# A change to a kernel

A Trainium2 kernel in raw Bass. Each change is traced through the code before it is run; then its result is given, and at the end why.

## The inputs

From the reference program:

~~~python
D_MODEL = 1024
BATCH = 1
SEQ = 256
DEPTH = 2
N_A_LAYERS = DEPTH // 2
N_B_LAYERS = DEPTH - N_A_LAYERS
N_SUBLAYERS = 3
GLA_HEADS = 4
GLA_DK = D_MODEL // 2 // GLA_HEADS
GLA_DV = D_MODEL // GLA_HEADS
GLA_GATE_RANK = 16
GLA_TAU = 16.0
GLA_CHUNK = 64
MLA_HEADS = 8
QK_NOPE = 128
QK_ROPE = 64
V_HEAD = 128
KV_LORA = 256
Q_LORA = 384
ROPE_THETA = 10000.0
Q_BLOCK = 128
D_FF = 2816
EPS = 1e-6
MAX_POS_OFFSET = 1024
N_MIXERS = 2
N_CONV_LAYERS = (DEPTH + N_MIXERS - 1) // N_MIXERS
N_ATTN_LAYERS = DEPTH // N_MIXERS
CONV_WIDTH = 3
ATT_HEADS = 8
ATT_HEAD_DIM = D_MODEL // (2 * ATT_HEADS)
PEER_HEADS = 8
PEER_KEYS = 128
PEER_N_EXPERTS = PEER_KEYS * PEER_KEYS
PEER_TOPK = 16
PEER_QK_DIM = 256
PEER_HALF = PEER_QK_DIM // 2
PEER_CHUNK = 128
DEEPNORM_ALPHA = (2.0 * DEPTH) ** 0.25
DEEPNORM_BETA = (8.0 * DEPTH) ** -0.25
LN_EPS = 1e-5
_drawn_inputs = setup_inputs
def setup_inputs(seed=0):
    out = dict(first_inputs(seed))
    for name, value in second_inputs(seed + 1).items():
        if name != "x":
            out[name + "_2"] = value
    return out
def setup_inputs(seed=0):
    import zlib
    import numpy as np
    out = dict(_drawn_inputs(seed))
    spreads = {}
    factors = {'kv_cond_b': 6.726, 'mla_g_q': 3.668, 'attn_subln_g_2': 22.784}
    for name, (base, spread) in spreads.items():
        noise = np.random.default_rng([zlib.crc32(name.encode()), seed]).standard_normal(out[name].shape)
        drawn = base * np.exp(spread * noise) if base else spread * noise
        out[name] = __import__('jax').numpy.asarray(drawn.astype(out[name].dtype))
    for name, factor in factors.items():
        out[name] = (out[name] * factor).astype(out[name].dtype)
    return out
~~~

## The kernel

This version passes the check below. Parts that the changes do not touch are left out, as marked.

~~~python
from contextlib import ExitStack
import numpy as np
import concourse.bass as bass
from concourse import mybir
F32 = mybir.dt.float32
I32 = mybir.dt.int32
U32 = mybir.dt.uint32
ALU = mybir.AluOpType
ACT = mybir.ActivationFunctionType
AX = mybir.AxisListType.X
P = 128
T = 256
TB = T // P
# ... lines 14 to 26 left out
NSLOT = PH * PK
# ... lines 28 to 34 left out
PAIRS = 8
GROUP = 2
STEPS = NSLOT // GROUP
# ... lines 38 to 74 left out
def _program(nc, ctx, a, out, stages):
# ... lines 76 to 88 left out
    ident = sb("ident", [P, P])
# ... lines 90 to 159 left out
    p_dots, p_gel = small[:, 64:64 + PAIRS], small[:, 80:80 + PAIRS]
    p_w = small[:, 112:112 + PAIRS]
    p_diag = sb("p_diag", [P, PAIRS, P])
# ... lines 163 to 172 left out
    s_g = gout[:].rearrange("p (b n) -> p b n", b=TB)
# ... lines 174 to 176 left out
    far_acc = p_diag[:].rearrange("p s t -> p (s t)").rearrange("p (r n) -> p r n", r=2)
# ... lines 178 to 233 left out
    pair_loaded = [sem(f"pair_loaded{i}") for i in range(PAIRS)]
    dot_done = sem("dot_done")
    v_used = sem("v_used")
    w_ready = sem("w_ready")
    gelu_ready = sem("gelu_ready")
    diag_ready = sem("diag_ready")
# ... lines 240 to 321 left out
    def mod_source(st):
# ... lines 323 to 329 left out
        i, m = divmod(n - 7, 2)
# ... lines 331 to 366 left out
    def far_source(r):
        m, j = divmod(r, 6)
        return a["ada_w_2"][1, m].rearrange("(p k) n -> p k n", p=P)[:, :, HALF * j:HALF * (j + 1)]
    def far_row(r):
        m, j = divmod(r, 6)
# ... lines 372 to 378 left out
    def norm_rows(eng, n, landed):
        i, m = divmod(n - 7, 2)
# ... lines 381 to 400 left out
    def _(sp):
# ... lines 402 to 446 left out
        def chunk(b, c):
            n = CHUNKS * b + c
            if n >= 2:
                bb, cc = divmod(n - 2, CHUNKS)
# ... lines 451 to 475 left out
    def pool_gathers(pool):
        rows = a["peer_uv_2"].rearrange("l e n -> (l e) n")
        for n in range(4 * NSLOT):
            if n % 32 == 0:
                pool.wait_ge(idx_ready, n // 32 + 1)
            if n < PAIRS and n % 2 == 0:
                pool.wait_ge(a_full, LAST_QUERY[n // 2] + 1)
            if n >= PAIRS:
                pool.wait_ge(v_used, n - PAIRS + 1)
            c = n % (TB * NSLOT)
            pool.indirect_dma_start(
                out=pair(n % PAIRS), out_offset=None, in_=rows,
                in_offset=bass.IndirectOffsetOnAxis(ap=s_idx[:, c:c + 1], axis=0),
            ).then_inc(pair_loaded[n % PAIRS], 16)
    @block.gpsimd
    def _(pool):
# ... lines 492 to 500 left out
        link(pool.memset(ident[:], 0.0))
# ... lines 502 to 504 left out
        link(pool.affine_select(out=ident[:], in_=ident[:], compare_op=ALU.not_equal, fill=1.0, base=0,
# ... lines 506 to 554 left out
    def _(pe):
# ... lines 556 to 603 left out
        def turn_block(u, b):
            pe.wait_ge(h_ready, t_h.next())
            for g in range(2):
                ps = open_unit(u)
                for j in range(4):
                    ins = pe.transpose(ps[:, j * P:(j + 1) * P], h[:, b, (4 * g + j) * P:(4 * g + j + 1) * P],
                                       ident[:])
# ... lines 611 to 703 left out
        def gla(st):
# ... lines 705 to 747 left out
            for b in range(TB):
                ps = open_unit(u)
                for hh in range(GH):
                    ins = pe.transpose(ps[:, hh * P:(hh + 1) * P], g_eu[:, hh, b * P:(b + 1) * P], ident[:])
# ... lines 752 to 761 left out
            for n in range(NCH - 1):
                b, c = divmod(n, 2)
# ... lines 764 to 793 left out
        def kv(st):
# ... lines 795 to 801 left out
            for b in range(TB):
# ... lines 803 to 805 left out
                for j in range(2):
                    pe.transpose(ps[:, j * P:(j + 1) * P], kv_c[:, b, j * P:(j + 1) * P], ident[:])
                pe.transpose(ps[:, 2 * P:3 * P], kv_r[:, b, :], ident[:]).then_inc(unit_full, 1)
# ... lines 809 to 816 left out
        def mla(st):
# ... lines 818 to 825 left out
            for b in range(TB):
                pe.wait_ge(yT_ready, t_turned.next())
                ps = open_unit(u)
                for j in range(3):
                    ins = pe.transpose(ps[:, j * P:(j + 1) * P], m_c[:, b, j * P:(j + 1) * P], ident[:])
# ... lines 831 to 839 left out
            for b in range(TB):
                pe.wait_ge(yT_ready, t_turned.next())
                ps = open_unit(u)
                for j in range(4):
                    ins = pe.transpose(ps[:, j * P:(j + 1) * P], m_qr[:, b, j * P:(j + 1) * P], ident[:])
# ... lines 845 to 858 left out
            def turn(u, s, b):
                pe.wait_ge(att_ready, t_att.next())
                ps = open_unit(u)
                for hh in range(2):
                    for kb in range(b + 1):
                        ins = pe.transpose(ps[:, (2 * hh + kb) * P:(2 * hh + kb + 1) * P],
                                           m_p[:, s % 2, hh, kb * P:(kb + 1) * P], ident[:])
# ... lines 866 to 886 left out
        def conv(st):
# ... lines 888 to 890 left out
            pe.transpose(ps[:, 0:24], cw24[:], ident[0:24, 0:24]).then_inc(unit_full, 1)
# ... lines 892 to 896 left out
            have(u - 1)
            u = block_by_weights(u, slot(i, KD, HALF), 1)
            hook(st, 0, 6)
            for j in range(1, 6):
                arrived(i + j)
                u = by_weights(u, slot(i + j, KD, HALF), hT, KD, 4)
                hook(st, j, 6)
            pe.wait_ge(yT_ready, t_turned.next())
            project(st, i + 6, c_gc, KD, 6)
        a_units, d_units = Turn(), Turn()
        def open_a():
            if a_units.n >= 2:
                pe.wait_ge(a_stored, a_units.n - 1)
            return psW[a_units.n % 2]
        def have_a(n):
            pe.wait_ge(a_stored, n)
        def pause(clock, step):
            while clock.n < step:
                clock.next()
                yield
        def turn_a(src, b):
            pe.wait_ge(h_ready, t_h.next())
            for g in range(2):
                ps = open_a()
                for j in range(4):
                    ins = pe.transpose(ps[:, j * P:(j + 1) * P], src[:, b, (4 * g + j) * P:(4 * g + j + 1) * P], ident[:])
                ins.then_inc(a_full, 1)
                a_units.next()
            return a_units.n
        def keys_a():
            ps = open_a()
            for j in range(2):
                ins = pe.transpose(ps[:, j * P:(j + 1) * P], t_sk[:, j, :], ident[:])
            ins.then_inc(a_full, 1)
            a_units.next()
        def scores_a(buf, queries):
            have_a(queries)
            ps = open_a()
            for j in range(4):
                ins = pe.matmul(ps[:, j * P:(j + 1) * P], t_qT[:, buf, j, :], t_skT[:, j % 2, :], start=True, stop=True)
            ins.then_inc(a_full, 1)
            a_units.next()
        def rows(phase, g):
            b = phase % TB
            for i in range(GROUP * g, GROUP * g + GROUP):
                n = phase * NSLOT + i
                pe.wait_ge(diag_ready, n + 1)
                for f in range(2):
                    ins = pe.matmul(psF[:, b, f * HALF:(f + 1) * HALF], p_diag[:, n % PAIRS, :],
                                    row_v(n % PAIRS)[:, f * HALF:(f + 1) * HALF],
                                    start=(i == 0), stop=(i == NSLOT - 1), skip_group_check=True)
                ins.then_inc(v_used, 1)
        def first_queries():
            turned, asked = [0, 0], {}
            def turn(b):
                turned[b] = turn_a(h, b)
            def query(j, b):
                if b == 0:
                    arrived(peer8.w + j)
                have_a(turned[b])
                w = slot(peer8.w + j, KD, HALF)
                ps = open_a()
                for t in range(4):
                    for k in range(KD):
                        ins = pe.matmul(ps[:, t * P:(t + 1) * P], w[:, k, t * P:(t + 1) * P],
                                        hT[:, k, b * P:(b + 1) * P], start=(k == 0), stop=(k == KD - 1))
                ins.then_inc(a_full, 1)
                asked[j, b] = a_units.next()
            def scores(j, b):
                scores_a(b, asked[j, b])
                assert a_units.n == SCORE_UNIT[b][j] + 1
            pe.wait_ge(unit_stored, peer8.u)
            turn(0)
            pe.wait_ge(keys_loaded, 16)
            keys_a()
            query(0, 0)
            scores(0, 0)
            turn(1)
            query(0, 1)
            query(1, 0)
# ... lines 977 to 989 stand in the diff
            yield
            scores(3, 0)
            yield
            scores(3, 1)
            assert a_units.n == FIRST_UNITS
        def attend(b):
            clock = Turn()
            base = FIRST_UNITS + BLOCK_UNITS * b
            n = (b + 1) * P
            def chunk(c):
                i = CHUNKS * b + c
                pe.wait_ge(chunk_loaded[i % 2], 16 * (i // 2 + 1))
                return mring[:, i % 2].rearrange("p k n -> p (k n)")
            def by_features(c):
                w = chunk(c).rearrange("p (k n) -> p k n", k=KD)
                have_a(turned)
                ps = open_a()
                for t in range(2):
                    for k in range(KD):
                        ins = pe.matmul(ps[:, t * P:(t + 1) * P], w[:, k, t * P:(t + 1) * P],
                                        hT[:, k, b * P:(b + 1) * P], start=(k == 0), stop=(k == KD - 1))
                ins.then_inc(a_full, 1)
                assert a_units.n == base + CHUNK_UNIT[c]
                return a_units.next()
            def value(j):
                w = chunk(j).rearrange("p (k n) -> p k n", k=KD)
                have_a(turned)
                ps = open_a()
                for k in range(KD):
                    ins = pe.matmul(ps[:, 0:256], hT[:, k, b * P:(b + 1) * P], w[:, k, :],
                                    start=(k == 0), stop=(k == KD - 1))
                ins.then_inc(a_full, 1)
                assert a_units.n == base + CHUNK_UNIT[j]
                a_units.next()
            def score(j):
                have_a(base + CHUNK_UNIT[5 + 2 * j] + 1)
                if d_units.n:
                    pe.wait_ge(d_stored, d_units.n)
                for hh in range(2):
                    for part, ps in enumerate((psW[2], psM)):
                        r = slice(part * ADH, (part + 1) * ADH)
                        ins = pe.matmul(ps[:, hh * T:hh * T + n], t_q[r, 2 * j + hh, :], t_k[r, 2 * j + hh, 0:n],
                                        start=True, stop=True)
                        if hh:
                            ins.then_inc(d_full, 1)
                d_units.next(2)
            def turn_weights(j):
                pe.wait_ge(att_ready, t_att.next())
                ps = open_a()
                p = arena[:, (j % 2) * 1024:(j % 2 + 1) * 1024].rearrange("p (h s t) -> p h s t", h=2, s=2)
                for hh in range(2):
                    for kb in range(b + 1):
                        ins = pe.transpose(ps[:, (2 * hh + kb) * P:(2 * hh + kb + 1) * P],
                                           p[:, hh, 0, kb * P:(kb + 1) * P], ident[:])
                ins.then_inc(a_full, 1)
                assert a_units.n == base + TURN_UNIT[j]
                a_units.next()
            def apply(j):
                have_a(base + TURN_UNIT[j] + 1)
                aT = brow[:, j % 2, :].rearrange("p (h k t) -> p h k t", h=2, k=2)
                for hh in range(2):
                    hd = 2 * j + hh
                    for kb in range(b + 1):
                        ins = pe.matmul(psF[:, b, hd * P:(hd + 1) * P], aT[:, hh, kb, :],
                                        t_v[:, kb, hd * P:(hd + 1) * P], start=(kb == 0), stop=(kb == b),
                                        skip_group_check=True)
                if j == 3:
                    ins.then_inc(values_ready, 1)
            def output(i):
                w = chunk(12 + i).rearrange("p (k n) -> p k n", k=2)
                have_a(turned)
                for k in range(2):
                    for f in range(2):
                        ins = pe.matmul(psF[:, b, f * HALF:(f + 1) * HALF], hT[:, 2 * i + k, b * P:(b + 1) * P],
                                        w[:, k, f * HALF:(f + 1) * HALF], start=(i == k == 0), stop=(i == 3 and k == 1))
                ins.then_inc(o_used, 1)
            yield from pause(clock, 4)
            turned = turn_a(h, b)
            for j in range(4):
                yield from pause(clock, 5 + j)
# ... lines 1070 to 1126 left out
        def tail():
            beside = [first_queries(), attend(0), attend(1), iter(())]
            next(beside[0])
            for phase in range(4):
                for g in range(STEPS):
                    rows(phase, g)
                    next(beside[phase], None)
                for _ in beside[phase]:
# ... lines 1135 to 1144 left out
    def _(act):
# ... lines 1146 to 1153 left out
        def root_mean_square(st, src, b):
            link(act.activation(h[:, b, :], src, ACT.Square, scale=D ** -0.5, accum_out=sums[:, b:b + 1]))
            act.activation(roots[:, b:b + 1], sums[:, b:b + 1], ACT.Sqrt, bias=eps6).then_inc(root_ready, 1)
        def roots_of(src, acc, parts, width, junk):
            for j in range(parts):
                ins = act.activation(junk(j), src(j), ACT.Square, scale=width ** -0.5, accum_out=acc[:, j:j + 1])
            link(ins)
            act.activation(acc[:, 0:parts], acc[:, 0:parts], ACT.Sqrt, bias=eps6).then_inc(act_result_ready, 1)
        def ffn(st):
            for j in range(FT):
                n = st.u + (2, 5)[j] if j < 2 else st.u + 4 + j
                full(n)
                if j >= 2:
                    have(st.u + (2, 5)[j - 2] if j < 4 else n - 2)
                act.activation(sg[:, j % 2, :], psW[n % 3][:, 0:T], ACT.Silu).then_inc(gate_ready, 1)
        def gla(st):
            for b in range(TB):
                have(st.u + 7 + b)
                link(act.activation(g_tmp[:, b, :], g_la[:, b, :], ACT.Abs))
                link(act.activation(g_tmp[:, b, :], g_tmp[:, b, :], ACT.Exp, scale=-1.0))
                act.activation(g_tmp[:, b, :], g_tmp[:, b, :], ACT.Ln, bias=ones[:, 0:1]).then_inc(act_result_ready, 1)
            have(st.u + 14)
            act.activation(g_r, g_r, ACT.Silu).then_inc(act_result_ready, 1)
            have(st.u + 16)
            act.activation(g_eb, g_b, ACT.Exp).then_inc(act_result_ready, 1)
            act.activation(g_en, g_b, ACT.Exp, scale=-1.0).then_inc(act_result_ready, 1)
            for hh in range(GH):
                for n in range(NCH):
                    e = (n + 1) * CH
                    ins = act.activation(g_eu[:, hh, e - CH:e], g_b[:, hh, e - CH:e], ACT.Exp, scale=-1.0,
                                         bias=g_b[:, hh, e - 1:e])
            ins.then_inc(act_result_ready, 1)
            have(st.u + 34)
            roots_of(lambda j: h[:, j // 4, (j % 4) * GDV:(j % 4 + 1) * GDV], stats, 8, GDV,
                     lambda j: g_junk[:, j, :])
        def kv(st):
            for b in range(TB):
                have(st.u + 2 + 3 * b)
                roots_of(lambda j: kv_raw[:, b, 0:KVL], stats[:, b:b + 1], 1, KVL,
                         lambda j: h[:, b, 0:KVL])
        def mla(st):
            for b in range(TB):
                have(st.u + 2 + 3 * b)
                roots_of(lambda j: m_c[:, b, :], stats[:, b:b + 1], 1, QL,
                         lambda j: h[:, b, 0:QL])
            for s in range(8):
                n = (s // 4 + 1) * P
                act.wait_ge(act_input_ready, t_in.next())
                for hh in range(2):
                    ins = act.activation(m_p[:, s % 2, hh, 0:n], m_p[:, s % 2, hh, 0:n], ACT.Exp,
                                         bias=stats[:, 8 + 4 * (s % 2) + hh:9 + 4 * (s % 2) + hh],
                                         accum_out=stats[:, 10 + 4 * (s % 2) + hh:11 + 4 * (s % 2) + hh])
                ins.then_inc(act_result_ready, 1)
        def conv(st):
            pass
        a_units = Turn()
        def store_a(dst, src, scale=1.0):
            u = a_units.n
            act.wait_ge(a_full, u + 1)
            act.activation(dst, src(psW[u % 2]), ACT.Copy, scale=scale).then_inc(a_stored, 1)
            a_units.next()
        def pause(clock, step):
            while clock.n < step:
                clock.next()
                yield
        def quarters(ps):
            return ps[:].rearrange("p (a t) -> p a t", a=4)
        def halves(ps):
            return ps[:, 0:2 * P].rearrange("p (a t) -> p a t", a=2)
        def turned_a(b):
            for g in range(2):
                store_a(hT[:, 4 * g:4 * g + 4, b * P:(b + 1) * P], quarters)
        def keys_a():
            store_a(t_skT, halves)
        def root(b):
            act.wait_ge(var_ready, t_var.next())
            act.activation(roots[:, b:b + 1], lnag[:, b, 1:2], ACT.Sqrt, bias=eps5).then_inc(root_ready, 1)
        def chosen_exp():
            act.wait_ge(act_input_ready, t_in.next())
            act.activation(s_if, s_if, ACT.Exp).then_inc(act_result_ready, 1)
        def rows(phase, g):
# ... lines 1235 to 1251 stand in the diff
            def scores(j, b):
                assert a_units.n == SCORE_UNIT[b][j]
                store_a(t_sc[b][:, 4 * j:4 * j + 4, :], quarters)
            clock = Turn()
            root(0)
            turned_a(0)
            keys_a()
            query(0)
            root(1)
            scores(0, 0)
            turned_a(1)
            query(1)
            query(0)
            chosen_exp()
# ... lines 1266 to 1286 stand in the diff
                chosen_exp()
        def attend(b):
            clock = Turn()
            base = FIRST_UNITS + BLOCK_UNITS * b
            n = (b + 1) * P
            def value(j):
                store_a(t_v[:, b, 256 * j:256 * j + 256], lambda ps: ps[:, 0:256])
            def query(j):
                store_a(t_q[:, 2 * j:2 * j + 2, :], halves, ADH ** -0.5)
            def key(j):
                store_a(t_k[:, 2 * j:2 * j + 2, b * P:(b + 1) * P], halves)
            def turned_weights(j):
                dst = brow[:, j % 2, :].rearrange("p (h k t) -> p h k t", h=2, k=2)[:, :, 0:b + 1, :]
                store_a(dst, lambda ps: ps[:].rearrange("p (h k t) -> p h k t", h=2, k=2)[:, :, 0:b + 1, :])
            def exps(j):
                act.wait_ge(act_input_ready, t_in.next())
                p = arena[:, (j % 2) * 1024:(j % 2 + 1) * 1024].rearrange("p (a t) -> p a t", a=4)
                for a4 in range(4):
                    ins = act.activation(p[:, a4, 0:n], p[:, a4, 0:n], ACT.Exp, bias=t_max[:, j % 2, 0, a4:a4 + 1],
                                         accum_out=t_max[:, j % 2, 1, a4:a4 + 1])
                ins.then_inc(act_result_ready, 1)
            def asked(hd):
                store_a(t_qT[:, hd // 2 % 2, 2 * (hd % 2):2 * (hd % 2) + 2, :], halves)
            def scores(j):
                assert a_units.n == base + BLOCK_SCORE_UNIT[j]
                store_a(t_sc[0][:, 4 * j:4 * j + 4, :], quarters)
            yield from pause(clock, 2)
            root(b)
            yield from pause(clock, 5)
            turned_a(b)
            for j in range(4):
                yield from pause(clock, 6 + j)
                value(j)
            yield from pause(clock, 10)
            query(0)
            yield from pause(clock, 11)
            key(0)
            yield from pause(clock, 12)
            query(1)
            yield from pause(clock, 13)
            key(1)
            exps(0)
            yield from pause(clock, 14)
            query(2)
            yield from pause(clock, 15)
            key(2)
            exps(1)
            yield from pause(clock, 16)
            turned_weights(0)
            query(3)
            yield from pause(clock, 17)
            key(3)
            exps(2)
            yield from pause(clock, 18)
            turned_weights(1)
            yield from pause(clock, 19)
            exps(3)
            yield from pause(clock, 20)
            turned_weights(2)
            yield from pause(clock, 22)
            turned_weights(3)
            yield from pause(clock, 24)
            act.wait_ge(act_input_ready, t_in.next())
            act.activation(stats[:, 0:8], stats[:, 0:8], ACT.Sqrt, scale=1.0 / (2 * ADH), bias=eps5)\
                .then_inc(act_result_ready, 1)
            yield from pause(clock, 26)
            turned_a(b)
            yield from pause(clock, 31)
            root(b)
            yield from pause(clock, 34)
            turned_a(b)
            yield from pause(clock, 35)
            keys_a()
            for hd in range(PH):
                yield from pause(clock, 35 + hd)
                asked(hd)
                if hd % 2 == 0 and hd:
                    scores(hd // 2 - 1)
            yield from pause(clock, 43)
            scores(3)
# ... lines 1367 to 1374 left out
        def tail():
            beside = [first_queries(), attend(0), attend(1), finish_first()]
            next(beside[0])
            for phase in range(4):
                for g in range(STEPS):
                    rows(phase, g)
                    next(beside[phase], None)
                for _ in beside[phase]:
# ... lines 1383 to 1409 left out
    def _(dve):
# ... lines 1411 to 1423 left out
        def store_row(st, j):
            dve.wait_ge(m_reduced, st.m + j + 1)
            kind, half = divmod(j, 2)
# ... lines 1427 to 1659 left out
        def mla(st):
# ... lines 1661 to 1701 left out
            for s in range(8):
                b, g = divmod(s, 4)
# ... lines 1704 to 1727 left out
                for g in range(2):
                    ps = psW[u % 3][:].rearrange("p (a b) -> p a b", a=2)
                    k = 4 * (j % 2) + 2 * g
                    if j < 4:
                        u = store(u, (c_gb if j < 2 else c_gc)[:, k:k + 2, :], ps)
                    else:
                        full(u)
                        dve.tensor_tensor(c_z[:, k:k + 2, 2:], c_gc[:, k:k + 2, :], ps, ALU.mult)\
                            .then_inc(unit_stored, 1)
                        u += 1
                hook(st, j, 6)
            dve.wait_ge(unit_stored, u)
            for w in range(3):
                for k in range(KD):
                    z, c = c_z[:, k, w:w + T], c_w[:, w * KD + k:w * KD + k + 1]
                    if w == 0:
                        ins = dve.tensor_scalar(c_gc[:, k, :], z, c, None, ALU.mult)
                    else:
                        ins = dve.scalar_tensor_tensor(c_gc[:, k, :], z, c, c_gc[:, k, :], ALU.mult, ALU.add)
                link(ins)
            dve.tensor_tensor(c_gc, c_gc, c_gb, ALU.mult).then_inc(yT_ready, 1)
            hook(st, 6, 6)
        def pause(clock, step):
            while clock.n < step:
                clock.next()
                yield
        def top16(vals, best, where, groups):
            for half_best in range(2):
                sl = slice(8 * half_best, 8 * half_best + 8)
                for g in range(groups):
                    ins = dve.max(best[:, g, sl], vals[:, g, :])
                link(ins)
                for g in range(groups):
                    ins = dve.max_index(where[:, g, sl], best[:, g, sl], vals[:, g, :])
                if half_best == 0:
                    for g in range(groups):
                        ins = dve.match_replace(vals[:, g, :], best[:, g, sl], vals[:, g, :], NEG)
                link(ins)
                yield
        def choose(phase, j, sc, scores):
            dve.wait_ge(a_stored, scores + 1)
            b, first = phase % TB, 32 * j
            yield from top16(sc[:, 4 * j:4 * j + 4, :], s_sv, s_si, 4)
            dve.tensor_copy(s_sf, s_si)
            sv = s_sv.rearrange("p (h s) k -> p h s k", s=2)
            sf = s_sf.rearrange("p (h s) k -> p h s k", s=2)
            link(dve.tensor_tensor(t_cand, sv[:, :, 0, :].unsqueeze(3).to_broadcast([P, 2, PK, PK]),
                                   sv[:, :, 1, :].unsqueeze(2).to_broadcast([P, 2, PK, PK]), ALU.add))
            yield from top16(arena[:, 5632:6144].rearrange("p (h n) -> p h n", h=2), s_ts,
                             s_pos.rearrange("p (h k) -> p h k", h=2), 2)
            for s in range(2):
                if s == 0:
                    link(dve.tensor_scalar(s_ij, s_pos, 4, None, ALU.logical_shift_right))
                else:
                    link(dve.tensor_scalar(s_ij, s_pos, 15, None, ALU.bitwise_and))
                link(dve.tensor_copy(s_if, s_ij))
                link(dve.tensor_tensor(s_oh, s_if.unsqueeze(2).to_broadcast([P, 32, PK]),
                                       p_iota.unsqueeze(1).to_broadcast([P, 32, PK]), ALU.is_equal))
                oh = s_oh.rearrange("p (h k) i -> p h k i", h=2)
                link(dve.tensor_tensor(oh, oh, sf[:, :, s, :].unsqueeze(2).to_broadcast([P, 2, PK, PK]), ALU.mult))
                link(dve.tensor_reduce(s_e[:, s, :], s_oh, AX, ALU.add))
                if s == 0:
                    yield
            link(dve.scalar_tensor_tensor(s_e[:, 0, :], s_e[:, 0, :], float(NK), s_e[:, 1, :], ALU.mult, ALU.add))
            dve.tensor_scalar(s_idx[:, b * NSLOT + first:b * NSLOT + first + 32], s_e[:, 0, :],
                              float(phase // TB * NK * NK), None, ALU.add).then_inc(idx_ready, 1)
            lg = s_if.rearrange("p (h k) -> p h k", h=2)
            dve.tensor_tensor(lg, s_ts, s_ts[:, :, 0:1].to_broadcast([P, 2, PK]), ALU.subtract).then_inc(act_input_ready, 1)
            yield
            from_act()
            link(dve.tensor_reduce(s_sum, lg, AX, ALU.add))
            link(dve.reciprocal(s_sum, s_sum))
            link(dve.tensor_tensor(s_g[:, b, first:first + 32].rearrange("p (h k) -> p h k", h=2), lg,
                                   s_sum.unsqueeze(2).to_broadcast([P, 2, PK]), ALU.mult))
            yield
        def rows(phase, g):
            b = phase % TB
            for i in range(GROUP * g, GROUP * g + GROUP):
                n = phase * NSLOT + i
                c = n % PAIRS
# ... lines 1808 to 1813 stand in the diff
        def finish_block(b, done, loaded):
            normalise(b, loaded).then_inc(x_done, 1)
            dve.wait_ge(x_done, done)
        def first_choices():
            for _ in choose(0, 0, t_sc[0], SCORE_UNIT[0][0]):
                pass
            yield
            for b in range(TB):
                for j in range(1 - b, 4):
                    yield from choose(b, j, t_sc[b], SCORE_UNIT[b][j])
        def attend(b):
            clock = Turn()
            base = FIRST_UNITS + BLOCK_UNITS * b
            n = (b + 1) * P
            def biased(j):
                if j >= 2:
                    dve.wait_ge(a_full, base + TURN_UNIT[j - 2] + 1)
                p = arena[:, (j % 2) * 1024:(j % 2 + 1) * 1024].rearrange("p (h s t) -> p h s t", h=2, s=2)
                dve.wait_ge(d_full, d_units.next(2))
                for part, bank in enumerate((psW[2], psM)):
                    ps = bank[:].rearrange("p (h t) -> p h t", h=2)
                    for hh in range(2):
                        ins = dve.scalar_tensor_tensor(p[:, hh, part, 0:n], dist[:, 2 * P - n:], -(2.0 ** -(2 * j + hh + 1)),
                                                       ps[:, hh, 0:n], ALU.mult, ALU.add)
                    ins.then_inc(d_stored, 1)
                dve.wait_ge(d_stored, d_units.n)
                dve.reduce_max(t_max[:, j % 2, 0, :], p.rearrange("p h s t -> p (h s) t")[:, :, 0:n], AX, negate=True)\
                    .then_inc(act_input_ready, 1)
            def combined(j):
                p = arena[:, (j % 2) * 1024:(j % 2 + 1) * 1024].rearrange("p (h s t) -> p h s t", h=2, s=2)
                r = t_max[:, j % 2, 1, :]
                from_act()
                link(dve.reciprocal(r, r))
                for hh in range(2):
                    ins = dve.tensor_scalar(p[:, hh, 1, 0:n], p[:, hh, 1, 0:n], r[:, 2 * hh + 1:2 * hh + 2], neg_lam,
                                            ALU.mult, ALU.mult)
                link(ins)
                for hh in range(2):
                    ins = dve.scalar_tensor_tensor(p[:, hh, 0, 0:n], p[:, hh, 0, 0:n], r[:, 2 * hh:2 * hh + 1],
                                                   p[:, hh, 1, 0:n], ALU.mult, ALU.add)
                ins.then_inc(att_ready, 1)
            o, ps = h[:, b, :], psF[:, b, :]
            ov, pv = o.rearrange("p (a t) -> p a t", a=AH), ps.rearrange("p (a t) -> p a t", a=AH)
            yield from pause(clock, 2)
            dve.wait_ge(v_used, (b + 1) * NSLOT)
            norm_sums(b, M[:, 0, 2, :])
            yield from pause(clock, 3)
            finish_block(b, 2 * b + 1, 1 + 2 * b)
            yield from pause(clock, 4)
            prepare_block(b, M_at)
            for j in range(4):
                yield from pause(clock, 13 + 2 * j)
                biased(j)
                yield from pause(clock, 14 + 2 * j)
                combined(j)
            yield from pause(clock, 24)
            dve.wait_ge(values_ready, b + 1)
            link(dve.tensor_copy(o, ps))
            link(dve.tensor_tensor(o, o, ps, ALU.mult))
            dve.tensor_reduce(stats[:, 0:8], ov, AX, ALU.add).then_inc(act_input_ready, 1)
            yield from pause(clock, 25)
            from_act()
            link(dve.reciprocal(stats[:, 0:8], stats[:, 0:8]))
            link(dve.tensor_tensor(ov, pv, stats[:, 0:8].unsqueeze(2).to_broadcast([P, AH, P]), ALU.mult))
            dve.scalar_tensor_tensor(ov, ov, 1.0 - LAMBDA_INIT, g_sub.unsqueeze(1).to_broadcast([P, AH, P]),
                                     ALU.mult, ALU.mult).then_inc(h_ready, 1)
            yield from pause(clock, 31)
            dve.wait_ge(o_used, 4 * (b + 1))
            norm_sums(b, M_at[:, 2, :])
            yield from pause(clock, 32)
            finish_block(b, 2 * b + 2, 2 + 2 * b)
            yield from pause(clock, 33)
            prepare_block(b, M_p1)
            yield from pause(clock, 38)
            for j in range(4):
                yield from choose(2 + b, j, t_sc[0], base + BLOCK_SCORE_UNIT[j])
        def finish_first():
            clock = Turn()
            yield from pause(clock, 2)
            dve.wait_ge(v_used, 3 * NSLOT)
            norm_sums(0, M_p1[:, 2, :])
            yield from pause(clock, 3)
            normalise(0, 5).then_inc(x_done, 1)
        def tail():
            beside = [first_choices(), attend(0), attend(1), finish_first()]
            next(beside[0])
            for phase in range(4):
                for g in range(STEPS):
                    rows(phase, g)
# ... lines 1903 to 1908 stand in the diff
        d_units = Turn()
        t_gate = Turn()
        dve.wait_ge(cact_ready, 1)
        dve.tensor_copy(cb, cact[:, 0, :].unsqueeze(2).to_broadcast([P, KD, P])).then_inc(cb_ready, 1)
        store_row(stages[0], 0)
        dve.wait_ge(x_loaded, 16)
        dve.sem_inc(x_ready, TB)
        for n in (2, 3):
            dve.wait_ge(first_loaded[n], 16)
            w, acc = first_row(n), macc[:, n % 2, :]
            link(dve.tensor_scalar(acc, w[:, 0, :], cact[:, 0, 0:1], None, ALU.mult))
            for k in range(1, KD):
                ins = dve.scalar_tensor_tensor(acc, w[:, k, :], cact[:, 0, k:k + 1], acc, ALU.mult, ALU.add)
                if k < KD - 1:
                    link(ins)
            ins.then_inc(first_summed, 1)
            store_row(stages[0], n - 1)
        dve.wait_ge(const_ready, 1)
        store_row(stages[0], 3)
        table = {"ffn": ffn, "gla": gla, "kv": kv, "mla": mla, "conv": conv}
        prepare(stages[0], 0)
        store_block(stages[0].u, 0)
        prepare(stages[0], 1)
        dve.wait_ge(misc_loaded, 16 * MISC)
        posf, ang, kk = small[:, 10:12], view(7168, TB, 32), view(7232, 2, 64)
        rv = rope[:].rearrange("p s b c -> p s (b c)")
        angf = arena[:, 7168:7232]
        link(dve.tensor_copy(posf, small[:, 8:10].bitcast(I32)))
        for b in range(TB):
            ins = dve.tensor_scalar(ang[:, b, :], invf[:], posf[:, b:b + 1], None, ALU.mult)
        link(ins)
        magic = 1.5 * 2.0 ** 23
        for s in range(2):
            ins = dve.tensor_scalar(kk[:, s, :], angf, 1.0 / (2 * np.pi), 0.25 * (1 - s), ALU.mult, ALU.add)
        link(ins)
        link(dve.tensor_scalar(kk, kk, magic, None, ALU.add))
        link(dve.tensor_scalar(kk, kk, -magic, None, ALU.add))
        link(dve.scalar_tensor_tensor(rv, kk, -6.28125, angf.unsqueeze(1).to_broadcast([P, 2, 64]), ALU.mult, ALU.add))
        c2 = 0.00193500518798828125
        link(dve.scalar_tensor_tensor(rv, kk, -c2, rv, ALU.mult, ALU.add))
        link(dve.scalar_tensor_tensor(rv, kk, -(2 * np.pi - 6.28125 - c2), rv, ALU.mult, ALU.add))
        link(dve.tensor_scalar(rv[:, 0, :], rv[:, 0, :], np.pi / 2, None, ALU.add))
        link(dve.tensor_scalar(rv, rv, 3.1415925, -3.1415925, ALU.min, ALU.max))
        lv = lamt[:].rearrange("p (a b c) -> p a b c", a=2, b=2)
        lp = view(7424, 2, ADH)
        link(dve.tensor_tensor(lp, lv[:, :, 0, :], lv[:, :, 1, :], ALU.mult))
        dve.tensor_reduce(lam2, lp, AX, ALU.add).then_inc(act_input_ready, 1)
        from_act(2)
        link(dve.tensor_tensor(neg_lam, lam2[:, 1:2], lam2[:, 0:1], ALU.subtract))
        link(dve.tensor_scalar(neg_lam, neg_lam, -LAMBDA_INIT, None, ALU.add))
        for st in stages[:-1]:
            table[st.kind](st)
            for b in range(TB):
                if st.kind != "kv":
                    finish(st, b)
                prepare(stages[st.n + 1], b)
                if b == 0 and st is not conv7:
                    store_block(stages[st.n + 1].u, 0)
        tail()
_INS = ["x", "c", "positions", "cond_w", "cond_b", "norm_g", "ffn_w_gu", "ffn_w_down", "gla_w_in",
        "gla_w_gate_up", "gla_b_gate", "gla_g_out", "gla_w_out", "kv_g_in", "kv_cond_w", "kv_cond_b",
        "mla_w_kv_a", "mla_g_kv", "mla_w_kv_b", "mla_w_dq", "mla_g_q", "mla_w_uq", "mla_w_out",
        "c_2", "ada_w_2", "ada_b_2", "ln_g_2", "ln_b_2", "conv_w_in_2", "conv_w_2", "conv_w_out_2",
        "attn_lambda_2", "attn_subln_g_2", "peer_w_q_2",
        "peer_sub_keys_2"]
def kernel(**inputs):
    import concourse.bacc as _bacc
    from concourse.bass_utils import run_bass_kernel_spmd as _run
    nc = _bacc.Bacc("TRN2", target_bir_lowering=False, num_devices=1)
    arrays, args = {}, {}
    given = {name: np.ascontiguousarray(inputs[name]) for name in _INS}
    given["inv_freq"] = (np.float32(THETA) ** (-np.arange(0, ROPE, 2, dtype=np.float32) / np.float32(ROPE)))\
        .astype(np.float32)
    given["peer_uv_2"] = np.concatenate([inputs["peer_u_2"], inputs["peer_v_2"]], axis=-1)
    w = inputs["attn_w_qkv_2"][0].reshape(KD, P, 3, 4, 256).transpose(2, 3, 1, 0, 4).reshape(3, 4, P, 2048)
    wo = inputs["attn_w_o_2"][0].reshape(4, 2, P, D).transpose(0, 2, 1, 3).reshape(4, P, 2048)
    wq = inputs["peer_w_q_2"][1].reshape(KD, P, PH, 256).transpose(2, 1, 0, 3).reshape(PH, P, 2048)
    qk = [w[i, j] for j in range(4) for i in range(2)]
    given["tail_w_2"] = np.ascontiguousarray(np.stack([*w[2], *qk, *wo, *wq]))
    for name, v in given.items():
# ... lines 1989 to 1994 left out
~~~

## The check

Each version is built for the chip and then run in the instruction-level simulator with its race detector on. The run must end, and the outputs must be finite and agree with the reference within bounds. A version can fail by a data race, a semaphore race, a deadlock, NaN or inf, wrong values, a read of memory that it has not written, or a refusal by the build. The simulator fills memory that was never written with NaN and refuses most reads of bytes that still belong to an earlier tile.

## Change 1, to the kernel above

~~~diff
--- before.py
+++ after.py
@@ -977,13 +977,11 @@
             scores(0, 1)
             query(1, 1)
             scores(1, 0)
-            yield
             query(2, 0)
             scores(1, 1)
+            query(2, 1)
             yield
-            query(2, 1)
             scores(2, 0)
-            yield
             query(3, 0)
             scores(2, 1)
             query(3, 1)
@@ -1235,17 +1233,9 @@
             b = phase % TB
             for i in range(GROUP * g, GROUP * g + GROUP, GROUP):
                 n = phase * NSLOT + i
-                c, done = n % PAIRS, n // GROUP + 1
+                c = n % PAIRS
                 act.wait_ge(dot_done, n + GROUP)
                 act.activation(p_gel[:, c:c + GROUP], p_dots[:, c:c + GROUP], ACT.Gelu).then_inc(gelu_ready, 1)
-                act.wait_ge(gelu_ready, done)
-                for s in range(GROUP):
-                    act.activation(p_w[:, c + s:c + s + 1], p_gel[:, c + s:c + s + 1], ACT.Copy,
-                                   scale=s_g[:, b, i + s:i + s + 1]).then_inc(w_ready, 1)
-                act.wait_ge(w_ready, done * GROUP)
-                for s in range(GROUP):
-                    act.activation(p_diag[:, c + s, :], ident[:], ACT.Copy, scale=p_w[:, c + s:c + s + 1])\
-                        .then_inc(diag_ready, 1)
         def first_queries():
             def query(b):
                 store_a(t_qT[:, b], quarters)
@@ -1266,21 +1256,20 @@
             scores(0, 1)
             query(1)
             scores(1, 0)
-            yield
-            yield from pause(clock, 1)
             query(0)
             scores(1, 1)
-            yield from pause(clock, 2)
+            yield
             query(1)
             scores(2, 0)
             query(0)
-            yield from pause(clock, 3)
+            yield from pause(clock, 1)
             scores(2, 1)
             query(1)
-            yield from pause(clock, 4)
+            yield from pause(clock, 2)
             scores(3, 0)
+            yield from pause(clock, 3)
+            scores(3, 1)
             yield from pause(clock, 5)
-            scores(3, 1)
             chosen_exp()
             for i in range(2, 8):
                 yield from pause(clock, 7 * i - 2)
@@ -1808,6 +1797,14 @@
                 dve.wait_ge(pair_loaded[c], 16 * (n // PAIRS + 1))
                 dve.scalar_tensor_tensor(row_u(c), row_u(c), 1.0, h[:, b, :], ALU.mult, ALU.mult,
                                          accum_out=p_dots[:, c:c + 1]).then_inc(dot_done, 1)
+            if phase or g:
+                weights(*divmod(phase * STEPS + g - 1, STEPS))
+        def weights(phase, g):
+            dve.wait_ge(gelu_ready, phase * STEPS + g + 1)
+            for i in range(GROUP * g, GROUP * g + GROUP):
+                c = i % PAIRS
+                dve.tensor_scalar(p_diag[:, c, :], ident[:], p_gel[:, c:c + 1], s_g[:, phase % TB, i:i + 1],
+                                  ALU.mult, ALU.mult).then_inc(diag_ready, 1)
         def prepare_block(b, rows_of):
             link(dve.tensor_tensor(h[:, b, :], x[:, b, :], rows_of[:, 1, :], ALU.mult))
             dve.tensor_tensor(h[:, b, :], h[:, b, :], rows_of[:, 0, :], ALU.add).then_inc(h_ready, 1)
@@ -1903,6 +1900,7 @@
                     next(beside[phase], None)
                 for _ in beside[phase]:
                     pass
+            weights(3, STEPS - 1)
             dve.wait_ge(v_used, 4 * NSLOT)
             norm_sums(1, M_p1[:, 2, :])
             normalise(1, 5).then_inc(x_done, 1)
~~~

### Trace

1. Hunks in order.
   - PE `first_queries`: two yields go. `query(2, 1)` moves before the first step, and `query(3, 1)` and the last scores move earlier. Touches psW[0/1], `a_full` and hT.
   - ACT `rows`: the `p_w` and `p_diag` activations and the waits on `gelu_ready` and `w_ready` go. Gelu stays.
   - ACT `first_queries`: stores move earlier. `chosen_exp` stays behind pause 5.
   - DVE `rows`: after its dots each step calls `weights` for the previous step. `weights` waits `gelu_ready` and writes `p_diag` from ident, `p_gel` and `s_g`, raising `diag_ready`.
   - DVE `tail`: `weights(3, STEPS - 1)` goes before the final `v_used` wait.

2. Counts. `s_idx` carries four groups of 32 per block, so NSLOT is 128 and STEPS is 64. Gelu raises `gelu_ready` once per step, and `weights(phase, g)` waits for `phase*64 + g + 1`. Step (0,0) waits 1, (1,0) waits 65, (3,63) waits 256. `rows(1,0)` calls `divmod(64 - 1, 64)` = (0,63), and `rows(0,0)` calls nothing. Steps (0,0) to (3,62) come from `rows` and (3,63) from the tail: 256 calls, 512 increments. PE's last `diag_ready` wait is 512. The slot `i % PAIRS` equals `n % PAIRS` because 128 is a multiple of 8.

3. Is the new instruction legal? `tensor_scalar` has one SBUF tensor input and two [P, 1] pointers from `small` and `gout`. The Trainium skill's Vector page requires two pointer scalars to share a dtype. Both feed what were fp32 activations; their declarations are left out, but `p_gel` shares `small` with float views and `s_g` takes float products. The old value was gelu times gate on the identity diagonal, and the new product is the same.

4. Overwriting `p_diag[c]` for pair n while PE still reads pair n-8? Pool gathers n only after `pool.wait_ge(v_used, n - PAIRS + 1)`, then `pair_loaded[c]` rises, and DVE waits it before dot n, hence before weights n. For n = 8 that is `v_used` ≥ 1, raised by the matmul that read slot 0. This closes it.

5. `p_gel` reuse: Gelu for n = 8 waits `dot_done` ≥ 10. Dot 8 waited the gather of 8, which waited `v_used` 1, whose matmul waited `diag_ready` 1, raised by the DVE read of `p_gel[0]`. The second column follows by dot 9. `p_dots[0]`, rewritten by dot 8, was read by Gelu 0, whose `gelu_ready` DVE waited before weights 0. The removed ACT waits guarded only removed instructions.

6. `s_g`: the write in `choose` is under `link`, whose body is left out but which chains dependent DVE pairs here. Choice k in phase 0 occupies steps 7k to 7k+6, so (0,1) is ready at step 6 and first used at step 16. The late read `weights(0,63)` falls in `rows(1,0)`, whereas phase 1 rewrites `s_g[:, 0]` only after step 38. `weights(1,63)` likewise precedes the phase 2 rewrite.

7. Is ident visible to DVE? Pool builds it; DVE waits `const_ready` (its raise is left out). In any case PE's transposes through ident precede `a_full`, ACT's store raises `a_stored`, and `choose(0, 0, ...)` on DVE waits that, well before the first weight.

8. Deadlock: PE `rows(0,g)` needs `weights(0,g)`, now issued inside DVE `rows(0,g+1)`. So DVE work beside step g, and the dots of step g+1, may need PE work beside step g-1 at most. Dots of step 3 read pairs 6 and 7, whose gather waits `LAST_QUERY[3]`. By name and index this is `query(3, 1)`, which now runs beside step 0. It needs `weights(0,0)`, issued in DVE `rows(0,1)`. Dots of steps 1 and 2 need `query(1,1)` and `query(2,1)`, both before step 0.

9. Can PE reach `query(3, 1)`? Call `query(2,0)` unit u. Then `scores(1,1)` is u+1, `query(2,1)` u+2, `scores(2,0)` u+3, `query(3,0)` u+4, `scores(2,1)` u+5, `query(3,1)` u+6. Each opens once the unit two back is stored, so u+2 needs u stored, which ACT does before its first yield. u+6 needs u+4, which ACT stores beside step 0, after Gelu 0 only. Unit order is unchanged on both engines, so the `SCORE_UNIT` assertions hold. `t_qT[0]` is overwritten by `query(3,0)` after `a_full` of a unit later than `scores(2,0)`, so that read is over.

10. ACT clock: at g = 0 it reaches pause 1, g = 1 stores `scores(2,1)` and `query(3,1)`, g = 2 `scores(3,0)`, g = 3 `scores(3,1)`, g = 5 `chosen_exp`. DVE gives the input at step 5 and waits the result at step 6. PE offers `scores(3,1)` beside step 2, so no cycle. Later pairs are 12/13, 19/20 and on to 47/48. DVE `choose(0,1)` at step 0 needs `scores(1,0)`, stored before step 0.

11. Phase boundaries: DVE waits `v_used` 128 in `attend(0)` beside step 2 of phase 1, and `weights(0,63)` went out in `rows(1,0)`. The same holds for 256, and for 384 in `finish_first`. The drain after step 63 holds the end of `choose(2, 3, ...)`: its input is at 38+21+5 = 64 and needs ACT only, whose `rows` need dots already issued. Dot 256 needs `v_used` 249, and weights through (1,62) supply 254.

12. `attend` under the one-step rule. PE's middle part is left out. Printed: PE `turn_a` at 4, values at 5 to 8, ACT one step later. ACT stores key 0 at 11, so a PE score at 12 would serve DVE `biased(0)` at 13. `biased(2)` at 17 waits turn 0, which ACT already stores at 16. DVE 24 waits `values_ready` two steps after ACT's `turned_weights(3)` at 22; DVE 31 waits `o_used` five steps after ACT 26; `choose` at 38 follows ACT's scores at 37. A DVE step that waits for PE work of the same step would hang, but no printed line shows one and the spacing leaves a step each time.

13. `p_diag` is also `far_acc`. The early users are left out; the first new write still follows dot 0 and Gelu 0, the gates the old write had. `w_ready` keeps no waiter.

14. Weighing: the riskiest change is the one-step delay of `diag_ready`, which PE's later work hangs on. For phase 0 it is closed by `query(3, 1)` moving beside step 0, and for the end by `weights(3, STEPS - 1)` before the `v_used` wait. The riskiest access, the `p_diag` overwrite, is closed by the `pair_loaded` wait. The remaining doubt is the unprinted PE steps of `attend`. The forecast is a pass.

Verdict before the run: it passes the check (chance of passing: 84 in 100).

### Result

The version passed the check. It also gave the right result on a Trainium2 chip.

## Why change 1 passed

A near version deadlocked:

~~~text
DeadlockException: Deadlock detected!
simulate(): machine quiescent with 45 timeline(s) still parked — deadlock:
  core 0 I-10561: parked on SemWait { wait: SyncWait { sync_type: semaphore, id: 170, ant_name: Some("dot_done"), wait_mode: sem_ge_imm, wait_value: Some(6), wait_reg: None }, receive_overhead_ns: 8 }
  core 0 I-12834: parked on SemWait { wait: SyncWait { sync_type: semaphore, id: 166, ant_name: Some("pair_loaded4"), wait_mode: sem_ge_imm, wait_value: Some(16), wait_reg: None }, receive_overhead_ns: 7 }
[cut]
~~~

From that version to this one:

~~~diff
--- before.py
+++ after.py
@@ -978,11 +978,9 @@
             query(1, 1)
             scores(1, 0)
-            yield
             query(2, 0)
             scores(1, 1)
+            query(2, 1)
             yield
-            query(2, 1)
             scores(2, 0)
-            yield
             query(3, 0)
             scores(2, 1)
@@ -1259,19 +1257,18 @@
             query(1)
             scores(1, 0)
-            yield
-            yield from pause(clock, 1)
             query(0)
             scores(1, 1)
-            yield from pause(clock, 2)
+            yield
             query(1)
             scores(2, 0)
             query(0)
-            yield from pause(clock, 3)
+            yield from pause(clock, 1)
             scores(2, 1)
             query(1)
-            yield from pause(clock, 4)
+            yield from pause(clock, 2)
             scores(3, 0)
+            yield from pause(clock, 3)
+            scores(3, 1)
             yield from pause(clock, 5)
-            scores(3, 1)
             chosen_exp()
             for i in range(2, 8):
~~~

The change delays each step's weights by one step: DVE `rows` runs its dots first and then calls `weights(*divmod(phase * STEPS + g - 1, STEPS))`. PE `rows(0,g)` waits `diag_ready`, so the dots of step g+1 must not need any PE work placed after PE `rows(0,g)`. By the code, the first gathers do depend on PE: `pool.wait_ge(a_full, LAST_QUERY[n // 2] + 1)` holds pairs 4 and 5 for, by its index, `query(2, 1)`, and pairs 6 and 7 for `query(3, 1)`. The `LAST_QUERY` table is left out.

The near version issued `query(2, 1)` beside step 1, after PE `rows(0,1)`. That needs `weights(0,1)`, which DVE issues only after the dots of step 2, that is pairs 4 and 5. Those wait for the gather. The message fits: `pair_loaded4` at 16 is the dot of n = 4, and `dot_done` at 6 is the Gelu of that step. The Pool and PE waits are likely among the cut lines.

Here `query(2, 1)` stands before the first yield and `query(3, 1)` beside step 0, so both precede PE `rows(0,1)`. ACT moves with them: it stores `query(2, 0)` before its first yield, which `open_a` needs before `query(2, 1)` may reuse the bank two units later.

The trace in hindsight. Steps 8 and 9 decided it: the one-step rule, then `query(2, 1)` before step 0 and `query(3, 1)` beside step 0, with the bank two units back stored in time. Recounted, these hold, as do the ACT steps 0, 1, 2, 3 and 5 in step 10 and the 254 in step 11.

Step 8 inferred `LAST_QUERY` from its name and index; the near run agrees for index 2. Step 12 inferred PE's middle part of `attend`, step 11 ACT's later part, and steps 3, 6, 7 and 13 declarations, `link`, the raise of `const_ready` and the early users of `far_acc`. The simulator pass leaves no deadlock or race there in its run; the separate chip result was also right.

To carry over. When a change delays one engine's output by a step of a software pipeline, recheck every load that is gated on work the consumer engine does beside its steps, and every bank store that this work needs, at every step where such a gate binds, the first steps included.
